# A change to a kernel

A Trainium2 kernel in raw Bass. Each change is traced through the code before it is run; then its result is given, and at the end why.

## The inputs

From the reference program:

~~~python
D_MODEL = 1024
BATCH = 1
SEQ = 256
DEPTH = 2
CHUNK = 128
N_SGU_GROUPS = 8
SGU_WIDTH = D_MODEL
SGU_GROUP = SGU_WIDTH // N_SGU_GROUPS
DIFF_HEAD_DIM = 64
N_DIFF_HEADS = D_MODEL // (2 * DIFF_HEAD_DIM)
DIFF_QK_WIDTH = N_DIFF_HEADS * 2 * DIFF_HEAD_DIM
DIFF_V_WIDTH = N_DIFF_HEADS * 2 * DIFF_HEAD_DIM
Q_BLOCK = 128
ROPE_THETA = 10000.0
N_BRANCH = 2
IN_WIDTH = 2 * SGU_WIDTH + 2 * DIFF_QK_WIDTH + DIFF_V_WIDTH + N_BRANCH * D_MODEL
SPLITS = [SGU_WIDTH, 2 * SGU_WIDTH, 2 * SGU_WIDTH + DIFF_QK_WIDTH,
          2 * SGU_WIDTH + 2 * DIFF_QK_WIDTH,
          2 * SGU_WIDTH + 2 * DIFF_QK_WIDTH + DIFF_V_WIDTH]
D_FF = 2816
ALPHA = (2.0 * DEPTH) ** 0.25
BETA = (8.0 * DEPTH) ** -0.25
LN_EPS = 1e-5
CHUNK_2 = 64
HEAD_DIM = 64
NORM_EPS = 1e-6
D_RWKV = D_MODEL // 2
N_RWKV_HEADS = D_RWKV // HEAD_DIM
D_CONV = D_MODEL // 2
CONV_WIDTH = 31
LORA_DECAY = 64
LORA_ICLR = 64
LORA_GATE = 128
GN_EPS = 1e-5 * HEAD_DIM
CONV_LN_EPS = 1e-5
N_C_LAYERS = DEPTH // 2
def setup_inputs(seed=0):
    out = dict(first_inputs(seed))
    for name, value in second_inputs(seed + 1).items():
        if name != "x":
            out[name + "_2"] = value
    return out
def setup_inputs(seed=0):
    import zlib
    import numpy as np
    out = dict(_drawn_inputs(seed))
    spreads = {}
    factors = {'gate_b': 8.0,
     'sgu_ln_g': 8.0,
     'sgu_ln_b': 8.0,
     'sgu_b': 8.0,
     'diff_ln_g': 8.0,
     'a_lnx_g_2': 4.812,
     'a_lnx_b_2': 3.525,
     'b_ln_g_2': 3.396,
     'b_ln_b_2': 3.613,
     'c_q_norm_g_2': 7.673,
     'c_k_norm_g_2': 8.0}
    for name, (base, spread) in spreads.items():
        noise = np.random.default_rng([zlib.crc32(name.encode()), seed]).standard_normal(out[name].shape)
        drawn = base * np.exp(spread * noise) if base else spread * noise
        out[name] = __import__('jax').numpy.asarray(drawn.astype(out[name].dtype))
    for name, factor in factors.items():
        out[name] = (out[name] * factor).astype(out[name].dtype)
    return out
~~~

## The kernel

This version passes the check below. Parts that the changes do not touch are left out, as marked.

~~~python
import math
from contextlib import ExitStack
import numpy as np
import concourse.bass as bass
import concourse.mybir as mybir
P = 128
T = 256
TB = T // P
D = 1024
KT = D // P
FF = 2816
STEP = 256
STEPS = FF // STEP
BODIES = (STEPS - 3) // 4
# ... lines 15 to 17 left out
UNIT = 2048
# ... lines 19 to 23 left out
HD = 64
# ... lines 25 to 39 left out
class Counts:
    def __init__(self, engine, held):
        self.engine, self.held = engine, held
# ... lines 43 to 45 left out
    def count(self, name, k=1):
        self.seen[name] = self.seen.get(name, 0) + k
    def next(self, name, k=1):
        self.count(name, k)
        return self.so_far(name)
    def hold(self):
        self.engine.sem_inc(self.held, 1)
USED = ("x", "w_in", "gate_b", "sgu_ln_g", "sgu_ln_b", "sgu_w", "sgu_b", "lam", "diff_ln_g", "w_branch", "w_out",
        "ffn_w1", "ffn_w3", "ffn_w2", "ln_g", "ln_b",
        "norm_gains_2", "ffn_w_gate_2", "ffn_w_up_2", "ffn_w_down_2", "a_w_in_2", "a_shift_mu_2",
# ... lines 56 to 58 left out
def program(nc, a, out):
# ... lines 60 to 71 left out
    wf = [sb(f"wf{s}", [P, UNIT])[:, :] for s in range(4)]
# ... lines 73 to 84 left out
    hid = sb("hid", [P, TB, STEP])
    sil = sb("sil", [P, TB, STEP])
# ... lines 87 to 89 left out
    scale = mhalf[:, P:P + 1]
# ... lines 91 to 94 left out
    ssq = sb("ssq", [P, 4])
# ... lines 96 to 109 left out
    for s, (f_at, h_at, l_at) in enumerate(((4096, 6144, 8192), (0, 10240, 12288)), 4):
        wf.append(part(f_at, UNIT))
# ... lines 112 to 125 left out
    rope2 = sil[:, :, :].rearrange("p b n -> p (b n)")
    qh, kh = ([t[:, w, :] for t in (hid, sil)] for w in range(2))
# ... lines 128 to 149 left out
    sumA = wf[5].rearrange("p (j k t) -> p j k t", j=4, k=4)
    sumA_h, sumA_l = (t[5].rearrange("p (j k t) -> p j k t", j=4, k=4) for t in (wh, wl))
    SUM1, SUM2, SUM3, SUM4 = range(4)
    bankX, bankY, bankZ = (bank[i][:, :] for i in (4, 5, 7))
# ... lines 154 to 160 stand in the diff
    new("tr", "xt_hi", "xt_ready", "x_ready", "gen0", "gen1")
    new("var", "rstd", "gains_ld", "dve", "act", "pool")
    new("sgu_ld", "v_ready", "sgw_tr", "sgw_ready", "sgu_mm", "ha_ready")
    new("rope", "rope_tr", "qk_ready")
    new("s_ready0", "s_ready1", "smax", "e_ready", "a_ready", "a_tr", "aT_ready", "o_ready", "o_out")
    new("o_sq", "hb_ready", "gate_on", "m_ready", "small_in", "small_out", "squared", "out_st")
    new("sq", "x_new", "done", "head_var", "head_rstd", "c_ld", "sel_ready", "cumT_ready", "eT1_tr", "eT1_ready")
    new("mu_ld", "ab_ld", "late_ld", "q_ready", "prev0_ld", "prev1_ld", "lmix", "lora_ready", "lora_tr", "loraT_ready", "ups_mm", "za_ready")
    new("sag_ready", "g_ready", "cum_mm", "exp_ready", "tot_mm", "tot_ready", "kk_ready", "k_new", "ab_ready", "rk_ready")
# ... lines 170 to 176 stand in the diff
    def bcast_row(ap, n):
        return bass.AP(tensor=ap.tensor, offset=ap.offset, ap=[[0, P], [1, n]])
    kq, kp = part(0, TB, RW), part(1024, TB, RW)
# ... lines 180 to 213 left out
    gate_up = sil[:, :, :].rearrange("p b n -> p (b n)")
# ... lines 215 to 226 left out
    N_t, D_t, DT_t, Z_t = ([wf[s][:, g * HALF:(g + 1) * HALF].rearrange("p (a t) -> p a t", a=4) for g in range(4)]
# ... lines 228 to 265 left out
    def _(sp):
        c = Counts(sp, SEM["held"])
        def load(s, *pieces, to=None):
            sp.wait_ge(SEM[f"lo{s}"], c.so_far(f"lo{s}"))
            c.count(f"lo{s}")
            for dst, src in pieces:
                sp.dma_start(dst, src).then_inc(SEM[to or f"ld{s}"], 16)
        def rows(w):
            return w.rearrange("(k p) n -> p k n", p=P)
        def up_unit(w1, w3, j, s, h, to=None):
            dst = wf[s].rearrange("p (k n) -> p k n", k=4)
            load(s, *((dst[:, :, m * STEP:(m + 1) * STEP],
                       rows(w)[:, 4 * h:4 * h + 4, ds(j * STEP, STEP)]) for m, w in enumerate((w1, w3))), to=to)
        def up(w1, w3, j, s):
            for h in range(2):
                up_unit(w1, w3, j, s + h, h)
        def down(w2, j, s=2):
            load(s, (wf[s].rearrange("p (k n) -> p k n", k=2), rows(w2[ds(j * STEP, STEP), :])))
        def half_panel(w, col, s, h):
            load(s, (wf[s].rearrange("p (k n) -> p k n", k=4), rows(w)[:, 4 * h:4 * h + 4, ds(col, HALF)]))
# ... lines 286 to 288 left out
        def ffn(w1, w3, w2, led=False, next_led=False, first=False):
            if not led:
                up(w1, w3, 0, 4)
            if not next_led:
                up(w1, w3, 1, 0)
            down(w2, 0)
# ... lines 295 to 297 left out
            for i in range(BODIES):
                ja, jb, jc, jd = range(2 + 4 * i, 6 + 4 * i)
                if i == 0:
                    up_unit(w1, w3, ja, 3, 0)
                    up_unit(w1, w3, ja, 4, 1)
                    down(w2, 1)
                up_unit(w1, w3, jb, 3, 0)
                up_unit(w1, w3, jb, 1, 1)
                down(w2, ja, 0)
                up_unit(w1, w3, jc, 4, 0)
                up_unit(w1, w3, jd, 1, 0, "b12_ld")
# ... lines 309 to 320 stand in the diff
            for dst, src in ((mhalf[:, :], a["c_mhalf"]), (cs, a["c_rope"]), (tri, a["c_tri"]), (laminit, a["c_laminit"]),
                             (negm_f, a["c_negm"]), (identb_f, a["c_identb"])):
                sp.dma_start(dst, src).then_inc(SEM["const_ld"], 16)
        sp.dma_start(ident[:, :], a["c_ident"]).then_inc(SEM["start_ld"], 16)
        sp.dma_start(x[:, :, :], a["x"][0].rearrange("(b p) n -> p b n", p=P)).then_inc(SEM["start_ld"], 16)
        for n in STARTED:
            sp.sem_inc(SEM[n], 1)
        for l in range(DEPTH):
            w1, w3, w2 = (a[n][l] for n in ("ffn_w1", "ffn_w3", "ffn_w2"))
            w_in, w_br, w_out = (a[n][l] for n in ("w_in", "w_branch", "w_out"))
            ffn(w1[0], w3[0], w2[0], first=l == 0)
            for n, pair in enumerate((2, 0, 1, 0, 1, 0, 1, 0, 1, 0, 1, 0, 1)):
# ... lines 333 to 338 left out
            sp.wait_ge(SEM["hb_ready"], c.next("hb_ready", TB))
            up_unit(w1[1], w3[1], 0, 4, 0)
            for p in range(2):
                panel(w_out, p * HALF, p)
            up_unit(w1[1], w3[1], 0, 5, 1)
            ffn(w1[1], w3[1], w2[1], True)
        w1, w3, w2 = a["ffn_w_gate_2"], a["ffn_w_up_2"], a["ffn_w_down_2"]
        ffn(w1[0, 0], w3[0, 0], w2[0, 0])
# ... lines 347 to 350 left out
        load(0, (wf[0].rearrange("p (k n) -> p k n", k=KT), rows(wa)[:, :, 2560:2816]))
# ... lines 352 to 360 left out
        sp.wait_ge(SEM["dt_mm"], c.next("dt_mm", 24))
        up(w1[0, 1], w3[0, 1], 1, 0)
        sp.wait_ge(SEM["y_mm"], c.next("y_mm", TB))
        up(w1[0, 1], w3[0, 1], 0, 4)
        ffn(w1[0, 1], w3[0, 1], w2[0, 1], led=True, next_led=True)
        ffn(w1[1, 0], w3[1, 0], w2[1, 0])
# ... lines 367 to 370 left out
        load(4, (wf[4][:, 0:KT * FOX].rearrange("p (k n) -> p k n", k=KT), rows(wc)[:, :, 4 * D:4 * D + FOX]))
        for col, pair in ((HALF, 0), (D + HALF, 1), (2 * D + HALF, 0), (3 * D, 0), (3 * D + HALF, 1)):
            panel(wc, col, pair)
        for p in range(2):
            panel(a["c_w_out_2"][0], (1 - p) * HALF, p)
        sp.wait_ge(SEM["hb_ready"], c.next("hb_ready", 2 * TB))
        ffn(w1[1, 1], w3[1, 1], w2[1, 1])
        for b in range(TB):
            sp.wait_ge(SEM["done"], c.next("done"))
            sp.dma_start(out[0].rearrange("(b p) n -> p b n", p=P)[:, b, :], x[:, b, :]).then_inc(SEM["out_st"], 16)
        sp.wait_ge(SEM["out_st"], c.next("out_st", 16 * TB))
    @block.gpsimd
    def _(pool):
        c = Counts(pool, SEM["held"])
        def gains_load(*rows_):
            for i, r in enumerate(rows_):
                pool.dma_start(gains[:, i, :], bcast_row(r, D)).then_inc(SEM["gains_ld"], 16)
        def power(dst, src, n, got, to):
            pool.wait_ge(SEM[got], c.next(got))
            pool.tensor_tensor(dst, src, mhalf[:, 0:n], ALU.pow).then_inc(SEM[to], 1)
        def norm(b):
            power(rstd[:, b:b + 1], ve[:, b:b + 1], 1, "var", "rstd")
        def pre_norm(b):
# ... lines 394 to 407 stand in the diff
            pool.wait_ge(SEM["used5"], c.next("used5", 4))
            for dst, src in ((sgu_gb[:, 0, :], bcast_row(a["sgu_ln_g"][l:l + 1, :], D)),
                             (sgu_gb[:, 1, :], bcast_row(a["sgu_ln_b"][l:l + 1, :], D)),
# ... lines 411 to 419 left out
            layer_norm(l, 1)
            new_x()
            c.count("used5", 3)
# ... lines 423 to 428 stand in the diff
                    pre_norm(b)
# ... lines 430 to 437 stand in the diff
            new_x()
        for p in range(2):
            c.count(f"gen{p}", DIFF_GENS[p] * DEPTH)
            c.count(f"s_ready{p}", DHEADS // 2 * DEPTH)
            c.count("qk_ready", 4 * DEPTH)
        mu = a["a_shift_mu_2"]
# ... lines 444 to 450 stand in the diff
        pool.memset(kp[0:1, 0, :], 0.0).then_inc(SEM["pool"], 1)
        pool.dma_start(k_k, bcast_row(a["a_k_k_2"], RW)).then_inc(SEM["mu_ld"], 16)
        for dst, src in ((lora_up[0:64, :], a["a_decay_up_2"][0]),
# ... lines 454 to 461 left out
        for dst, src in ((gate_up, a["a_gate_up_2"][0]), (k_a, bcast_row(a["a_k_a_2"], RW)),
                         (iclr_base, bcast_row(a["a_iclr_base_2"], RW))):
            pool.dma_start(dst, src).then_inc(SEM["ab_ld"], 16)
        shift(kp, kq, "prev1_ld")
        for dst, src in ((convw_rows[0:31, :], a["b_conv_w_2"][0]), (convw_rows[31:32, :], a["b_conv_b_2"]),
                         (mu_r, bcast_row(mu[0:1, 0:RW], RW))):
# ... lines 468 to 473 left out
        for dst, src in ((r_k, bcast_row(a["a_r_k_2"].rearrange("o h n -> o (h n)"), RW)),
                         (conv_g, bcast_row(a["b_ln_g_2"], RW)), (conv_b, bcast_row(a["b_ln_b_2"], RW)),
                         (lnx_g, bcast_row(a["a_lnx_g_2"], RW)), (lnx_b, bcast_row(a["a_lnx_b_2"], RW))):
# ... lines 477 to 492 left out
        power(h_rstd[:, 0:8], h_sum[:, 0:8], 8, "head_var", "head_rstd")
        for b in range(TB):
            norm(b)
# ... lines 496 to 509 stand in the diff
        pool.wait_ge(SEM["used5"], c.next("used5", 7))
        pool.dma_start(sel[0:SEL, :, :], a["c_sel"]).then_inc(SEM["c_ld"], 16)
        head_norms()
        head_norms()
        pool.wait_ge(SEM["c_ld"], c.next("c_ld", 16 * 7))
        copy(selr, sel[0:SEL, :, :]).then_inc(SEM["sel_ready"], 1)
        head_norms()
# ... lines 517 to 522 stand in the diff
    def _(act):
        c = Counts(act, SEM["held"])
        def prep(s, dmas=1):
            act.wait_ge(SEM[f"ld{s}"], c.next(f"ld{s}", 16 * dmas))
            act.wait_ge(SEM[f"used{s}"], c.so_far(f"used{s}"))
            c.count(f"used{s}")
            act.activation(wh[s], wf[s], ACT.Copy).then_inc(SEM[f"hi{s}"], 1)
        def take_x(b, banks=(6, 7)):
            for r in range(2):
                act.wait_ge(SEM["tr"], c.next("tr"))
                act.activation(xTh[:, 4 * r:4 * r + 4, b * P:(b + 1) * P],
                               bank[banks[r]][:, :].rearrange("p (k t) -> p k t", k=4), ACT.Copy).then_inc(SEM["xt_hi"], 1)
        def cast(s, src):
# ... lines 536 to 541 stand in the diff
        def c_silu(to, src):
            act.activation(to[:, 0:STEP], src[:, 0:STEP], ACT.Silu).then_inc(SEM["h_silu"], 1)
        def silus():
            for b in range(TB):
                silu(b, 4 + b)
        def silu(b, bk):
            act.activation(sil[:, b, :], bank[bk][:, 0:STEP], ACT.Silu).then_inc(SEM["h_silu"], 1)
# ... lines 549 to 551 left out
        def take_hidden(b, i):
            act.wait_ge(SEM["ht_tr"], c.next("ht_tr"))
            act.activation(hTh[i][:, :, b * P:(b + 1) * P],
                           bank[6][:, :].rearrange("p (k t) -> p k t", k=2)[:, :, b * P:(b + 1) * P], ACT.Copy)\
               .then_inc(SEM["ht_hi"], 1)
        def square_sum(b):
# ... lines 558 to 561 left out
            for h in range(2):
                act.activation(y[:, b, h * HALF:(h + 1) * HALF], bank[2 * b + h][:, :], ACT.Square,
                               accum_out=ssq[:, 2 * b + h:2 * b + h + 1]).then_inc(SEM["sq"], 1)
        def new_square_sum(b):
            act.wait_ge(SEM["x_new"], c.next("x_new"))
            act.activation(y[:, b, :], x[:, b, :], ACT.Square, accum_out=ssq[:, 2 * b:2 * b + 1]).then_inc(SEM["sq"], 1)
# ... lines 568 to 588 left out
            prep(2)
        def take_both(i, bk=6):
            act.wait_ge(SEM["ht_tr"], c.next("ht_tr"))
# ... lines 592 to 598 stand in the diff
            c.count("used4")
            half = UNIT // 2
            act.activation(wh[4][:, 0:half], wf[4][:, 0:half], ACT.Copy).then_inc(SEM["first_hi"], 1)
            act.activation(wh[4][:, half:UNIT], wf[4][:, half:UNIT], ACT.Copy).then_inc(SEM["hi4"], 1)
# ... lines 603 to 618 left out
        def ffn(before, after):
# ... lines 620 to 623 left out
            for i in range(BODIES):
                if i == 0:
                    prep(1, 2)
                    prep(3, 2)
                    act.wait_ge(SEM["t_made"], c.next("t_made"))
                    cast(5, wf[5])
# ... lines 630 to 637 left out
                    act.wait_ge(SEM["used1"], c.so_far("used1"))
                    silus()
                    prep(1, 2)
# ... lines 641 to 652 stand in the diff
                act.wait_ge(SEM["c_made"], c.next("c_made"))
                c_silu(C11, C11)
# ... lines 655 to 662 stand in the diff
                c_silu(C22, C22)
                prep(1, 2)
                if i < BODIES - 1:
# ... lines 666 to 668 left out
                if i < BODIES - 1:
# ... lines 670 to 672 left out
                act.wait_ge(SEM["c_made"], c.next("c_made"))
# ... lines 674 to 727 left out
        for l in range(DEPTH):
            ffn(LN if l else None, (1, LN))
            if l == 0:
                act.wait_ge(SEM["const_ld"], c.next("const_ld", 16 * 6))
# ... lines 732 to 743 left out
            def take_panel(n):
                for b in range(TB):
                    act.wait_ge(SEM["rope_tr"], c.next("rope_tr"))
                    act.activation(qkT[:, n // 2, 4 * (n % 2):4 * (n % 2) + 4, b * P:(b + 1) * P],
                                   bank[6 + b][:, :].rearrange("p (h t) -> p h t", h=4), ACT.Copy,
                                   scale=HD ** -0.5 if n < 2 else 1.0).then_inc(SEM["qk_ready"], 1)
# ... lines 750 to 754 left out
            evac(3, 1, lambda b, t: act.activation(val[:, b, 0:HALF], t, ACT.Copy))
            take_panel(3)
            preps(1)
            evac(1, 0, lambda b, t: act.activation(val[:, b, HALF:D], t, ACT.Copy))
# ... lines 759 to 767 left out
            def take_turned():
                act.wait_ge(SEM["a_tr"], c.next("a_tr"))
                act.activation(aT, bank[6][:, 0:384].rearrange("p (k t) -> p k t", k=3), ACT.Copy).then_inc(SEM["aT_ready"], 1)
            def take_output(h):
# ... lines 772 to 777 left out
                act.activation(y[:, :, h * P:(h + 1) * P], bank[7][:, 0:T].rearrange("p (b e) -> p b e", b=TB), ACT.Copy)\
                   .then_inc(SEM["o_out"], 1)
                c.count("o_out")
            for h, s in enumerate((2, 3, 0, 1, 2, 3, 2, 3)):
# ... lines 782 to 812 left out
            ffn(LN, (2, LN) if l < DEPTH - 1 else (2, LN_RMS))
        ffn(LN_RMS, (1, RMS))
# ... lines 815 to 817 left out
        for b in range(TB):
            ins = act.activation(glu[:, b, 0:256], bank[2 * b + 1][:, 256:512], ACT.Copy)
# ... lines 820 to 829 left out
        act.activation(loraT, bank[4][:, :].rearrange("p (w t) -> p w t", w=2), ACT.Copy).then_inc(SEM["loraT_ready"], 1)
        act.wait_ge(SEM["used3"], c.so_far("used3"))
        for b in range(TB):
            act.activation(glu[:, b, 256:512], bank[2 * b + 1][:, 0:256], ACT.Copy)
# ... lines 834 to 836 left out
        act.activation(convw, bank[5][:, 0:P].rearrange("p (c j) -> p c j", c=4), ACT.Copy).then_inc(SEM["cw_ready"], 1)
        prep(2)
        def lora_out(b):
# ... lines 840 to 843 left out
            act.activation(g_t[:, b, :], bank[4][:, :], ACT.Copy).then_inc(SEM["g_ready"], 1)
# ... lines 845 to 851 left out
        for b in range(TB):
            act.wait_ge(SEM["cum_mm"], c.next("cum_mm"))
            act.activation(rho[:, b, :], bank[6 + b][:, :], ACT.Exp, scale=DECAY).then_inc(SEM["exp_ready"], 1)
            act.activation(kappa[:, b, :], bank[6 + b][:, :], ACT.Exp, scale=-DECAY).then_inc(SEM["exp_ready"], 1)
        for b in range(TB):
            act.wait_ge(SEM["cum_mm"], c.next("cum_mm"))
            act.activation(alpha[:, b, :], bank[4 + b][:, :], ACT.Exp, scale=DECAY).then_inc(SEM["exp_ready"], 1)
        prep(0)
        prep(1)
        for b in range(TB):
            act.wait_ge(SEM["glu_tr"], c.next("glu_tr"))
            act.activation(gluT[:, :, CONV - 1 + b * P:CONV - 1 + (b + 1) * P],
                           bank[6 + b][:, :].rearrange("p (c t) -> p c t", c=4), ACT.Copy).then_inc(SEM["gluT_ready"], 1)
        act.wait_ge(SEM["tot_mm"], c.next("tot_mm"))
        act.activation(tot_s, bank[4][:, 0:4], ACT.Exp, scale=DECAY).then_inc(SEM["tot_ready"], 1)
        prep(2)
        def take_rows(g, w, bk):
            act.wait_ge(SEM["rows_tr"], c.next("rows_tr"))
            q = 2 * (g % 2)
            act.activation(rows_T[g // 2][:, q:q + 2, w:4:2, :],
                           bank[bk][:, :].rearrange("p (q w t) -> p q w t", q=2, w=2), ACT.Copy).then_inc(SEM["rows_ready"], 1)
        def copied(dst, i, at, got, to):
            act.wait_ge(SEM[got], c.next(got))
            act.activation(dst[merge_group(i)], bank[at + i % 2][:, :].rearrange("p (a t) -> p a t", a=4), ACT.Copy)\
               .then_inc(SEM[to], 1)
        def taken(dst, b, bk, got, to):
            act.wait_ge(SEM[got], c.next(got))
            act.activation(dst[:, b, :], bank[bk][:, :], ACT.Copy).then_inc(SEM[to], 1)
# ... lines 880 to 889 left out
        for g in range(4):
            act.wait_ge(SEM["dt0_mm"], c.next("dt0_mm"))
            act.activation(DT_t[g], bank[first_dt[g]][:, :].rearrange("p (a t) -> p a t", a=4), ACT.Copy).then_inc(SEM["dt0_ready"], 1)
# ... lines 893 to 909 left out
        def out_x(b, r, bk):
            act.wait_ge(SEM["tr"], c.next("tr"))
            act.activation(xTh[:, 4 * r:4 * r + 4, b * P:(b + 1) * P], bank[bk][:, :].rearrange("p (k t) -> p k t", k=4), ACT.Copy)\
# ... lines 913 to 930 left out
        ffn(RMS, (2, RMS))
        ffn(RMS, (1, RMS))
        into_mixer(RMS)
        def norm_in(s, at, half, squares=fsq):
            act.wait_ge(SEM[f"used{s}"], c.so_far(f"used{s}"))
            for b in range(TB):
                ins = act.activation(y[:, b, half * HALF:(half + 1) * HALF], bank[2 * b + at][:, :], ACT.Copy)
# ... lines 938 to 941 left out
        def take_heads(w, half, banks=(6, 7)):
# ... lines 943 to 972 left out
        act.activation(wh[4][:, 0:KT * FOX], wf[4][:, 0:KT * FOX], ACT.Copy).then_inc(SEM["hi4"], 1)
# ... lines 974 to 977 left out
        act.activation(fabs, fabs, ACT.Exp, scale=-1.0).then_inc(SEM["act"], 1)
# ... lines 979 to 981 left out
        evac(3, 0, lambda b, t: act.activation(fval[:, b, 0:HALF], t, ACT.Copy))
# ... lines 983 to 1000 left out
        evac(1, 0, lambda b, t: act.activation(fval[:, b, HALF:D], t, ACT.Copy))
# ... lines 1002 to 1027 left out
        ffn(RMS, None)
        square_sum(1)
    @block.vector
    def _(dve):
        c = Counts(dve, SEM["held"])
        def low(s):
# ... lines 1034 to 1036 left out
            dve.tensor_tensor(wl[s], wf[s], wh[s].bitcast(f32), ALU.subtract).then_inc(SEM[f"lo{s}"], 1)
        def low_of(s, src):
            dve.wait_ge(SEM[f"hi{s}"], c.next(f"hi{s}"))
            c.count(f"used{s}")
            c.count(f"lo{s}")
            dve.tensor_tensor(wl[s], src, wh[s].bitcast(f32), ALU.subtract).then_inc(SEM[f"lo{s}"], 1)
# ... lines 1043 to 1045 left out
        def block_sums():
# ... lines 1047 to 1053 left out
            dve.tensor_tensor(s3, A(0, 0, xTh), A(1, 0, xTh), ALU.subtract)
            settle(dve.tensor_tensor(s4, A(0, 0, xTl), A(1, 0, xTl), ALU.subtract))
            dve.tensor_tensor(s1, s1, s2, ALU.add)
            settle(dve.tensor_tensor(s3, s3, s4, ALU.add))
            settle(dve.tensor_tensor(s2, s1, A(0, 0, xTh), ALU.subtract))
            settle(dve.tensor_tensor(s2, s2, A(0, 0, xTl), ALU.subtract))
            settle(dve.tensor_tensor(s4, A(0, 1, xTh), s2, ALU.subtract))
            dve.tensor_tensor(s4, s4, A(0, 1, xTl), ALU.add).then_inc(SEM["t_made"], 1)
            c.count("t_made")
        def block_of(to, part, bk):
            dve.tensor_tensor(to, part, bk, ALU.add).then_inc(SEM["c_made"], 1)
        def c_gated(to, up, half):
            dve.wait_ge(SEM["h_silu"], c.next("h_silu"))
            dve.scalar_tensor_tensor(to[:, 0:STEP], to[:, 0:STEP], half, up[:, STEP:2 * STEP], ALU.mult, ALU.mult)\
# ... lines 1068 to 1075 left out
        def take_x(b, banks=(6, 7)):
            for r in range(2):
                dve.wait_ge(SEM["xt_hi"], c.next("xt_hi"))
                at = slice(4 * r, 4 * r + 4), slice(b * P, (b + 1) * P)
                dve.tensor_tensor(xTl[:, at[0], at[1]], bank[banks[r]][:, :].rearrange("p (k t) -> p k t", k=4),
                                  xTh[:, at[0], at[1]].bitcast(f32), ALU.subtract).then_inc(SEM["xt_ready"], 1)
                c.count("xt_ready")
        def gated(b, bk, half):
            dve.wait_ge(SEM["h_silu"], c.next("h_silu"))
            return dve.scalar_tensor_tensor(hid[:, b, :], sil[:, b, :], half, bank[bk][:, STEP:2 * STEP], ALU.mult, ALU.mult)
        def take_hidden(b, i):
            dve.wait_ge(SEM["ht_hi"], c.next("ht_hi"))
            at = slice(b * P, (b + 1) * P)
            dve.tensor_tensor(hTl[i][:, :, at], bank[6][:, :].rearrange("p (k t) -> p k t", k=2)[:, :, at],
                              hTh[i][:, :, at].bitcast(f32), ALU.subtract).then_inc(SEM["ht_ready"], 1)
# ... lines 1091 to 1102 left out
        def normalise(dst, src, gb, b, to, meanwhile=None):
            settle(dve.scalar_tensor_tensor(src[:, b, :], src[:, b, :], mv[:, b, 0:1], gb[:, 0, :], ALU.subtract, ALU.mult))
# ... lines 1105 to 1107 left out
            dve.scalar_tensor_tensor(dst[:, b, :], src[:, b, :], rstd[:, b:b + 1], gb[:, 1, :], ALU.mult, ALU.add)\
               .then_inc(SEM[to], 1)
# ... lines 1110 to 1112 left out
        def pre_var(b):
            dve.wait_ge(SEM["sq"], c.next("sq"))
            dve.tensor_scalar(ve[:, b:b + 1], ssq[:, 2 * b:2 * b + 1], 1.0 / D, RMS_EPS, ALU.mult, ALU.add)\
               .then_inc(SEM["pre_var"], 1)
        def pre(b, gain):
            dve.wait_ge(SEM["pre_rstd"], c.next("pre_rstd"))
            dve.scalar_tensor_tensor(y[:, b, :], x[:, b, :], rstd[:, b:b + 1], gain, ALU.mult, ALU.mult)\
               .then_inc(SEM["x_ready"], 1)
        class LayerNorm:
            def __init__(self, then_rms=False):
                self.then_rms, self.last, self.to_rms, self.layer_norm = then_rms, False, then_rms, True
# ... lines 1124 to 1133 left out
            def pre_variance(self, b):
                if self.then_rms:
                    pre_var(b)
            def pre_scaled(self, b):
                if self.then_rms:
                    pre(b, first_gain)
        class RmsNorm:
            def __init__(self, factor, last=False):
                self.factor, self.last, self.to_rms, self.layer_norm = factor, last, not last, False
            def variance(self, b):
# ... lines 1144 to 1146 left out
                settle(dve.tensor_tensor(ssq[:, 2 * b:2 * b + 1], ssq[:, 2 * b:2 * b + 1], ssq[:, 2 * b + 1:2 * b + 2], ALU.add))
                dve.tensor_scalar(ve[:, b:b + 1], ssq[:, 2 * b:2 * b + 1], 1.0 / (D * self.factor ** 2),
# ... lines 1149 to 1158 left out
            def pre_variance(self, b):
                if not self.last:
                    pre_var(b)
            def pre_scaled(self, b):
                if not self.last:
                    pre(b, gains[:, 1, :])
        def take_both(i, bk=6):
            dve.wait_ge(SEM["ht_hi"], c.next("ht_hi"))
            dve.tensor_tensor(hTl[i][:, :, :], bank[bk][:, :].rearrange("p (k t) -> p k t", k=2),
                              hTh[i][:, :, :].bitcast(f32), ALU.subtract).then_inc(SEM["ht_ready"], 1)
        def first_head(half):
            cols = UNIT // 2
            take_x(0)
            dve.wait_ge(SEM["first_hi"], c.next("first_hi"))
            dve.tensor_tensor(wl[4][:, 0:cols], wf[4][:, 0:cols], wh[4][:, 0:cols].bitcast(f32), ALU.subtract)\
               .then_inc(SEM["first_lo"], 1)
# ... lines 1175 to 1177 left out
            dve.tensor_tensor(wl[4][:, cols:UNIT], wf[4][:, cols:UNIT], wh[4][:, cols:UNIT].bitcast(f32), ALU.subtract)\
# ... lines 1179 to 1219 left out
        def ffn(before, after, half, first=False):
# ... lines 1221 to 1224 left out
            for i in range(BODIES):
# ... lines 1226 to 1238 left out
                low(4)
                take_both(1)
                dve.wait_ge(SEM["b12_ld"], c.next("b12_ld", 32))
# ... lines 1242 to 1258 stand in the diff
                block_of(C11, part_1, bankY)
# ... lines 1260 to 1266 stand in the diff
                c_gated(C22, C22, half)
                low(1)
                if i < BODIES - 1:
# ... lines 1270 to 1274 left out
                if i < BODIES - 1:
# ... lines 1276 to 1287 left out
            if after.layer_norm:
# ... lines 1289 to 1308 left out
        def out_of_mixer(norm):
            norm.variance(0)
            norm.scaled(0)
            norm.pre_variance(0)
            norm.pre_scaled(0)
# ... lines 1314 to 1320 stand in the diff
            if l == 0:
                dve.wait_ge(SEM["const_ld"], c.next("const_ld", 16 * 6))
            into_mixer(ln)
# ... lines 1324 to 1362 left out
            settle(dve.tensor_tensor(lam_c[:, 2:3], lam_c[:, 1:2], lam_c[:, 0:1], ALU.subtract))
            settle(dve.tensor_tensor(lam_c[:, 2:3], lam_c[:, 2:3], laminit[:, l, 0:1], ALU.subtract))
# ... lines 1365 to 1383 left out
            def maxima(h):
                dve.wait_ge(SEM[f"s_ready{h % 2}"], c.next(f"s_ready{h % 2}"))
                for j in range(4):
                    at = slice(0, P) if j < 2 else slice(P, P + T)
                    ins = dve.tensor_reduce(att[:, j:j + 1], bank[score_banks[h % 2][j % 2]][:, at], X, ALU.max, negate=True)
# ... lines 1389 to 1409 left out
            for h, s in enumerate((None, None, None, None, 2, 3, 2, 3)):
# ... lines 1411 to 1418 left out
                if s is not None:
# ... lines 1420 to 1473 left out
            ffn(ln, norm, 0.5)
        rms = RmsNorm(0.5)
        c.count("o_ready", 8 * DEPTH)
        ffn(norm, rms, 1.0)
# ... lines 1478 to 1485 left out
        for b in range(TB):
            ins = dve.tensor_tensor(lora_m[:, b, :], bank[2 * b + 1][:, 0:LORA], lora_q[:, b, :], ALU.subtract)
        ins.then_inc(SEM["gen1"], 1)
        def unmixed(dst, mu, at, s=None):
            if s is not None:
# ... lines 1491 to 1495 left out
            for b in range(TB):
                ins = dve.tensor_tensor(dst[:, b, :], bank[2 * b + at][:, :], kq[:, b, :], ALU.subtract)
# ... lines 1498 to 1554 left out
        def masked(dst, bk, mask, got, to):
            dve.wait_ge(SEM[got], c.next(got))
            dve.tensor_tensor(dst, bank[bk][:, :].rearrange("p (a t) -> p a t", a=4), four(mask), ALU.mult).then_inc(SEM[to], 1)
# ... lines 1558 to 1658 left out
        def out_x(b, r, bk):
            dve.wait_ge(SEM["xt_hi"], c.next("xt_hi"))
            at = slice(4 * r, 4 * r + 4), slice(b * P, (b + 1) * P)
            dve.tensor_tensor(xTl[:, at[0], at[1]], bank[bk][:, :].rearrange("p (k t) -> p k t", k=4),
                              xTh[:, at[0], at[1]].bitcast(f32), ALU.subtract).then_inc(SEM["xt_ready"], 1)
# ... lines 1664 to 1707 left out
        def half_x(b, r, bk):
            dve.wait_ge(SEM["xt_hi"], c.next("xt_hi"))
            at = slice(4 * r, 4 * r + 4), slice(b * P, (b + 1) * P)
            dve.tensor_tensor(xTl[:, at[0], at[1]], bank[bk][:, :].rearrange("p (k t) -> p k t", k=4),
                              xTh[:, at[0], at[1]].bitcast(f32), ALU.subtract).then_inc(SEM["xt_ready"], 1)
# ... lines 1713 to 1744 left out
        dve.tensor_tensor(wl[4][:, at], wf[4][:, at], wh[4][:, at].bitcast(f32), ALU.subtract).then_inc(SEM["lo4"], 1)
# ... lines 1746 to 1827 left out
        ffn(full, last, 1.0)
# ... lines 1829 to 1831 left out
    def _(pe):
        c = Counts(pe, SEM["held"])
# ... lines 1834 to 1867 left out
        def turn(b, src, ready, banks=(6, 7)):
# ... lines 1869 to 1881 left out
        def down(s, i, b, ks, first=False, last=False):
            t = slice(b * P, (b + 1) * P)
            for k in ks:
                for n in range(2):
                    r = slice(k * D + n * HALF, k * D + (n + 1) * HALF)
                    ins = three(bank[2 * b + n][:, :], hTh[i][:, k, t], hTl[i][:, k, t], wh[s][:, r], wl[s][:, r],
                                first and k == 0, last and k == 1)
            return ins
# ... lines 1890 to 1895 left out
        def both_down(s, i):
            pe.wait_ge(SEM["ht_ready"], c.next("ht_ready"))
            pe.wait_ge(SEM[f"lo{s}"], c.next(f"lo{s}"))
            for b in range(TB):
                ins = down(s, i, b, (0, 1))
# ... lines 1901 to 1906 left out
        def product(s, lhs, o, start, freed=None):
            pe.wait_ge(SEM[f"lo{s}"], c.next(f"lo{s}"))
            for q, (lh, ll) in enumerate(lhs):
# ... lines 1910 to 1929 left out
        def first_head():
# ... lines 1931 to 1934 left out
            pe.wait_ge(SEM["first_lo"], c.next("first_lo"))
# ... lines 1936 to 1955 left out
            down(2, 1, 0, (0, 1), first=True)
            down(2, 1, 1, (0, 1), first=True).then_inc(SEM["used2"], 1)
            pe.wait_ge(SEM["h_ready"], c.next("h_ready", 2))
            both_hidden()
        def skewed_head(src, ready):
# ... lines 1961 to 1970 left out
            down(2, 1, 0, (0, 1), first=True)
# ... lines 1972 to 1980 left out
            down(2, 1, 1, (0, 1), first=True).then_inc(SEM["used2"], 1)
            hidden(1)
        def ffn(src, ready, nxt):
# ... lines 1984 to 1987 left out
            for i in range(BODIES):
# ... lines 1989 to 2008 left out
                pe.wait_ge(SEM["snap"], c.next("snap"))
# ... lines 2010 to 2013 left out
                pe.wait_ge(SEM["snap"], c.next("snap"))
                product(0, A_sum(SUM1), bankX, False)
                both_down(4, 0)
                pe.wait_ge(SEM["snap"], c.next("snap"))
                product(2, A_sum(SUM4), bankX, False)
                pe.wait_ge(SEM["c_made"], c.next("c_made", 2))
                product(3, A(1, 1), bankZ, False, "used5" if i == BODIES - 1 else None)
                c.count("c_made")
# ... lines 2022 to 2028 left out
            down(2, 0, 0, (0,))
            hidden(0)
            down(2, 0, 0, (1,))
            pe.wait_ge(SEM["ht_ready"], c.next("ht_ready"))
            pe.wait_ge(SEM["lo3"], c.next("lo3"))
            down(3, 1, 0, (0, 1), last=True).then_inc(SEM["half"], 1)
            for h in range(2):
                unit(h, h, 1, bank[5][:, :])
            down(2, 0, 1, (0,))
            hidden(1)
            down(2, 0, 1, (1,)).then_inc(SEM["used2"], 1)
            if nxt is not None:
                turn(0, nxt, "x_ready", (4, 7))
            pe.wait_ge(SEM["ht_ready"], c.next("ht_ready"))
            down(3, 1, 1, (0, 1), last=True).then_inc(SEM["used3"], 1)
# ... lines 2044 to 2064 left out
        def turn_panel(n):
            for b in range(TB):
                pe.wait_ge(SEM["rope"], c.next("rope"))
                if 0 < n < 3:
                    pe.wait_ge(SEM["qk_ready"], c.next("qk_ready"))
                for q in range(4):
# ... lines 2071 to 2077 stand in the diff
            ffn(x, "x_ready" if l else None, x)
            if l == 0:
                pe.wait_ge(SEM["const_ld"], c.next("const_ld", 16 * 6))
# ... lines 2081 to 2197 left out
            ffn(x, "x_ready", x if l < DEPTH - 1 else y)
        c.count("e_ready", 4 * 8 * DEPTH)
        ffn(y, "x_ready", y)
# ... lines 2201 to 2255 left out
        def turn_rows(g, pair, bk):
            for i in range(2):
                q = 2 * (g % 2) + i
                for w, t in enumerate(pair):
# ... lines 2260 to 2308 left out
        def four_products(bk, left, right, to):
            for i in range(4):
                ins = pe.matmul(bank[bk][:, i * P:(i + 1) * P], left[:, i, :], right[:, i, :], start=True, stop=True)
            ins.then_inc(SEM[to], 1)
# ... lines 2313 to 2446 left out
        def turn_heads(half, banks=(6, 7)):
# ... lines 2448 to 2468 left out
        def turn_pairs():
# ... lines 2470 to 2472 left out
            for m, bk, to in ((1, 7, "eT1_tr"), (0, 6, "a_tr")):
                for j in range(3):
                    ins = pe.transpose(bank[bk][:, j * P:(j + 1) * P], fe_t[:, m, j * P:(j + 1) * P], ident[:, :])
                ins.then_inc(SEM[to], 1)
# ... lines 2477 to 2582 left out
    before, up_to = r[:, None] < r[None, :], r[:, None] <= r[None, :]
# ... lines 2584 to 2616 left out
~~~

## The check

Each version is built for the chip and then run in the instruction-level simulator with its race detector on. The run must end, and the outputs must be finite and agree with the reference within bounds. A version can fail by a data race, a semaphore race, a deadlock, NaN or inf, wrong values, a read of memory that it has not written, or a refusal by the build. The simulator fills memory that was never written with NaN and refuses most reads of bytes that still belong to an earlier tile. The race detector takes semaphore waits and drains, with what follows from them, as order. Queue order serves between TensorE's matmuls and transposes, except in the row-tile case below; on another engine it does not order a compute instruction's write after an earlier compute instruction's read, whatever the distance. It also counts as data races, when nothing orders them, two engines on one PSUM bank and 32-partition quadrant, reads included; two matmuls from different row tiles of one tiling mode into one bank and quadrant; and two Pool instructions in which different Q7 cores both read or both write the same 16 partitions, the cores being counted from each operand's start partition. A wait on an engine's compute instruction covers its earlier compute instructions. Most reads of SBUF or PSUM bytes last written under another tensor's name are refused, padding included.

## Change 1, to the kernel above

~~~diff
--- before.py
+++ after.py
@@ -154,7 +154,7 @@
     names = []
     def new(*ns):
         names.extend(ns)
-    new("held", "start_ld", "const_ld", "warm", "zeros", "first_hi", "first_lo", "half", "pre_var", "pre_rstd")
+    new("held", "start_ld", "const_ld", "first_hi", "first_lo", "half", "pre_var", "pre_rstd")
     for s in range(SLOTS):
         new(f"ld{s}", f"hi{s}", f"lo{s}", f"used{s}")
     new("up", "pb", "h_silu", "h_ready", "ht_tr", "ht_hi", "ht_ready")
@@ -170,7 +170,7 @@
     new("cw_tr", "cw_ready", "glu_ready", "glu_tr", "gluT_ready", "conv_done", "convT", "conv_n", "yb_ready", "v_in")
     new("rows_tr", "rows_ready", "gram_mm", "gram_ready", "n_ready", "turned", "z_mm", "zp_ready", "d_mm", "d_ready", "dt_mm", "dt_ready")
     new("w_mm", "w_ready", "u_mm", "u_ready", "s_mm", "state_in", "y_mm", "yc_ready", "yc_sq", "ya_ready")
-    new("b12_ld", "b22_ld", "t_made", "snap", "c_made")
+    new("b12_ld", "b22_ld", "t_made", "snap", "c_made", "t_sum")
     new("made", "gram_made", "d0_ready", "dt0_mm", "dt0_ready", "rk_made", "bonus_done", "post_made")
     SEM = {n: ctx.enter_context(nc.semaphore(n)) for n in names}
     block = ctx.enter_context(nc.Block())
@@ -309,12 +309,16 @@
                 up_unit(w1, w3, jd, 3, 1, "b22_ld")
                 up_unit(w1, w3, jc, 2, 1)
                 sp.wait_ge(SEM["lo3"], c.so_far("lo3"))
+                sp.wait_ge(SEM["act"], c.next("act", 2))
                 down(w2, jb, 4)
                 for n in ("lo0", "lo2", "lo3"):
                     c.count(n)
                 up(w1, w3, jd + 1, 0)
-                down(w2, jc, 4 if i < BODIES - 1 else 5)
+                if i < BODIES - 1:
+                    down(w2, jc, 4)
                 sp.wait_ge(SEM["lo3"], c.so_far("lo3"))
+                if i == BODIES - 1:
+                    down(w2, jc, 5)
                 down(w2, jd, 2)
             down(w2, STEPS - 1, 3)
         def constants_in():
@@ -394,14 +398,30 @@
             power(rstd[:, b:b + 1], ve[:, b:b + 1], 1, "pre_var", "pre_rstd")
         def new_x():
             pool.wait_ge(SEM["x_ready"], c.next("x_ready", TB))
-        def layer_norm(l, i):
+        def weight_sums(w1, w3):
+            def add(j, h, s):
+                pool.wait_ge(SEM["act"], c.next("act"))
+                to = wf[s].rearrange("p (k n) -> p k n", k=4)
+                for m, w in enumerate((w1, w3)):
+                    pool.dma_start(to[:, :, m * STEP:(m + 1) * STEP],
+                                   w.rearrange("(k p) n -> p k n", p=P)[:, 4 * h:4 * h + 4, j * STEP:(j + 1) * STEP],
+                                   accum_op=ALU.add).then_inc(SEM["t_sum"], 16)
+            for i in range(BODIES):
+                add(5 + 4 * i, 1, 1)
+                pool.wait_ge(SEM["t_sum"], c.next("t_sum", 32))
+                add(4 + 4 * i, 1, 5)
+                c.count("t_sum", 32)
+        def layer_norm(l, i, w1=None, w3=None):
             gains_load(a["ln_g"][l, i:i + 1, :], a["ln_b"][l, i:i + 1, :])
+            if w1 is not None:
+                weight_sums(w1, w3)
             for b in range(TB):
                 norm(b)
-        pool.memset(ssq[:, 0:1], 0.0).then_inc(SEM["warm"], 1)
+        pool.memset(ssq[:, 0:1], 0.0).then_inc(SEM["pool"], 1)
+        c.count("pool")
         pool.wait_ge(SEM["const_ld"], c.next("const_ld", 16 * 6))
         for l in range(DEPTH):
-            layer_norm(l, 0)
+            layer_norm(l, 0, a["ffn_w1"][l][0], a["ffn_w3"][l][0])
             new_x()
             gb = a["gate_b"][l]
             gains_load(gb[0:1, :], gb[1:2, :])
@@ -423,6 +443,7 @@
             gains_load(a["ln_g"][l, 2:3, :], a["ln_b"][l, 2:3, :])
             if l == DEPTH - 1:
                 pool.dma_start(first_gain, bcast_row(a["norm_gains_2"][0, 0:1, :], D)).then_inc(SEM["gains_ld"], 16)
+            weight_sums(a["ffn_w1"][l][1], a["ffn_w3"][l][1])
             for b in range(TB):
                 norm(b)
                 if l == DEPTH - 1:
@@ -430,8 +451,10 @@
             new_x()
         g2 = a["norm_gains_2"]
         copy = pool.tensor_copy
-        def two_norms(l, post, pre_l, pre):
+        def two_norms(l, post, pre_l, pre, ffn=None):
             gains_load(g2[l, post:post + 1, :], g2[pre_l, pre:pre + 1, :])
+            if ffn is not None:
+                weight_sums(a["ffn_w_gate_2"][l, ffn], a["ffn_w_up_2"][l, ffn])
             for b in range(TB):
                 norm(b)
                 pre_norm(b)
@@ -444,7 +467,7 @@
         for dst, src in ((mu_lora, bcast_row(mu[0:1, 1536:1792], LORA)), (mu_k, bcast_row(mu[0:1, RW:2 * RW], RW)),
                          (decay_base, bcast_row(a["a_decay_base_2"], RW))):
             pool.dma_start(dst, src).then_inc(SEM["mu_ld"], 16)
-        two_norms(0, 1, 0, 2)
+        two_norms(0, 1, 0, 2, 0)
         pool.dma_start(gflat[:, 0:1538], a["c_masks"]).then_inc(SEM["ab_ld"], 16)
         pool.wait_ge(SEM["used5"], c.next("used5", 4))
         pool.memset(lora_p[0:1, 0, :], 0.0)
@@ -496,14 +519,14 @@
         power(h_rstd[:, 8:16], h_sum[:, 8:16], 8, "head_var", "head_rstd")
         pool.wait_ge(SEM["ya_ready"], c.next("ya_ready", TB))
         two_norms(0, 3, 0, 4)
-        two_norms(0, 5, 1, 0)
+        two_norms(0, 5, 1, 0, 1)
         loads = [(fbias, a["c_forget_bias_2"].rearrange("o d -> d o")), (ones_c, a["c_ones"][0:FOX, 0:1])]
         for w, n in enumerate(("c_q_norm_g_2", "c_k_norm_g_2")):
             for m in range(2):
                 loads.append((qk_gain[m * HD:(m + 1) * HD, w:w + 1], a[n].rearrange("o d -> d o")))
         for dst, src in loads:
             pool.dma_start(dst, src).then_inc(SEM["c_ld"], 16)
-        two_norms(1, 1, 1, 2)
+        two_norms(1, 1, 1, 2, 0)
         def head_norms():
             for b in range(TB):
                 power(frs[:, b, :], fss[:, b, :], 8, "head_var", "head_rstd")
@@ -517,6 +540,7 @@
         head_norms()
         two_norms(1, 3, 1, 4)
         gains_load(g2[1, 5:6, :], g2[1, 5:6, :])
+        weight_sums(a["ffn_w_gate_2"][1, 1], a["ffn_w_up_2"][1, 1])
         for b in range(TB):
             norm(b)
     @block.scalar
@@ -536,6 +560,9 @@
             act.wait_ge(SEM[f"used{s}"], c.so_far(f"used{s}"))
             c.count(f"used{s}")
             act.activation(wh[s], src, ACT.Copy).then_inc(SEM[f"hi{s}"], 1)
+        def negate(to, src):
+            act.activation(to, src, ACT.Copy, scale=-1.0).then_inc(SEM["act"], 1)
+            c.count("act")
         def snapshot(to, s):
             act.wait_ge(SEM[f"used{s}"], c.so_far(f"used{s}"))
             act.activation(to, bankX, ACT.Copy).then_inc(SEM["snap"], 1)
@@ -592,7 +619,7 @@
             act.activation(hTh[i][:, :, :], bank[bk][:, :].rearrange("p (k t) -> p k t", k=2), ACT.Copy)\
                .then_inc(SEM["ht_hi"], 1)
         def first_head():
-            act.wait_ge(SEM["warm"], c.next("warm"))
+            act.wait_ge(SEM["pool"], c.next("pool"))
             act.activation(ssq[:, 1:2], ssq[:, 0:1], ACT.Silu)
             take_x(0)
             act.wait_ge(SEM["ld4"], c.next("ld4", 32))
@@ -641,12 +668,16 @@
                 prep(4, 2)
                 take_both(1)
                 prep(2, 2)
-                act.wait_ge(SEM["t_made"], c.next("t_made", 3))
+                act.wait_ge(SEM["t_made"], c.next("t_made"))
+                negate(wf[1], wf[1])
+                act.wait_ge(SEM["t_made"], c.next("t_made"))
                 cast(3, wf[4])
+                negate(wf[5], wf[4])
                 act.wait_ge(SEM["used1"], c.so_far("used1"))
                 silus()
+                cast(0, wf[0])
+                act.wait_ge(SEM["t_sum"], c.next("t_sum", 32))
                 cast(1, wf[1])
-                cast(0, wf[0])
                 take_both(0)
                 snapshot(part_1, 4)
                 prep(4)
@@ -655,8 +686,8 @@
                 act.wait_ge(SEM["b22_ld"], c.next("b22_ld", 32))
                 cast(2, wf[3])
                 snapshot(part_v, 3)
-                act.wait_ge(SEM["t_made"], c.next("t_made"))
-                cast(3, wf[2])
+                act.wait_ge(SEM["t_sum"], c.next("t_sum", 32))
+                cast(3, wf[5])
                 snapshot(part_5, 0)
                 prep(0, 2)
                 act.wait_ge(SEM["c_made"], c.next("c_made"))
@@ -1242,17 +1273,14 @@
                 dve.wait_ge(SEM["lo0"], c.so_far("lo0"))
                 dve.tensor_tensor(wf[0], wf[1], wf[4], ALU.subtract).then_inc(SEM["t_made"], 1)
                 dve.wait_ge(SEM["b22_ld"], c.next("b22_ld", 32))
-                dve.tensor_tensor(wf[1], wf[3], wf[1], ALU.subtract).then_inc(SEM["t_made"], 1)
-                dve.wait_ge(SEM["t_made"], c.next("t_made", 2))
-                dve.tensor_tensor(wf[4], wf[1], wf[4], ALU.add).then_inc(SEM["t_made"], 1)
+                dve.wait_ge(SEM["t_made"], c.next("t_made"))
+                dve.tensor_tensor(wf[4], wf[3], wf[0], ALU.subtract).then_inc(SEM["t_made"], 1)
                 low(2)
                 both_gated(half)
-                dve.wait_ge(SEM["t_made"], c.next("t_made"))
-                dve.tensor_tensor(wf[2], wf[2], wf[4], ALU.subtract).then_inc(SEM["t_made"], 1)
                 low_of(3, wf[4])
-                low_of(1, wf[1])
                 low_of(0, wf[0])
                 take_both(0)
+                low_of(1, wf[1])
                 dve.wait_ge(SEM["t_made"], c.next("t_made"))
                 dve.wait_ge(SEM["snap"], c.next("snap"))
                 dve.wait_ge(SEM["used2"], c.so_far("used2"))
@@ -1260,7 +1288,7 @@
                 low(4)
                 c_gated(C11, C11, half)
                 low_of(2, wf[3])
-                low_of(3, wf[2])
+                low_of(3, wf[5])
                 dve.wait_ge(SEM["snap"], c.next("snap", 2))
                 block_of(C22, part_5, bankZ)
                 low(0)
@@ -1314,7 +1342,7 @@
             low(0)
             take_x(0)
         norm = None
-        dve.memset(sil[:, 0, 0:P], 0.0).then_inc(SEM["zeros"], 1)
+        dve.memset(sil[:, 0, 0:P], 0.0).then_inc(SEM["first_lo"], 1)
         for l in range(DEPTH):
             ln = LayerNorm()
             ffn(norm, ln, 0.5, l == 0)
@@ -2071,7 +2099,7 @@
                     ins = pe.transpose(bank[6 + b][:, q * P:(q + 1) * P],
                                        y[:, b, (n % 2) * HALF + q * P:(n % 2) * HALF + (q + 1) * P], ident[:, :])
                 ins.then_inc(SEM["rope_tr"], 1)
-        pe.wait_ge(SEM["zeros"], c.next("zeros"))
+        pe.wait_ge(SEM["first_lo"], c.next("first_lo"))
         busy(12, 0, sil[:, 0, 0:P])
         pe.wait_ge(SEM["start_ld"], c.next("start_ld", 16 * 2))
         for l in range(DEPTH):
~~~

### Trace

1. The hunks in order.
- Semaphores: "warm" and "zeros" go, "t_sum" comes. Net count is one less.
- SP ffn: a new wait `act` +2 before `down(w2, jb, 4)`; in the last body `down(w2, jc, 5)` moves after the second `lo3` wait.
- Pool: `weight_sums` issues accumulating DMAs from w1/w3 into wf[1] and wf[5]. It is called inside the norms of seven or eight ffns. The memset of ssq now signals "pool", with `c.count("pool")`.
- ACT: `negate` on wf[1] in place and wf[4] into wf[5]; casts are reordered; `cast(3, wf[5])` replaces wf[2]; `first_head` waits on "pool".
- DVE: `t_made` steps change; `low_of(1)` moves after `take_both(0)`; `low_of(3, wf[5])`. The sil memset signals "first_lo".
- PE: the start wait is on "first_lo".

2. Algebra. Before: wf[0]=wf1−wf4. Let a=ja h1 (slot 4), b=jb h1 (slot 1), d=jd h1 (slot 3, b22), c=jc h1 (slot 2). Old: wf0=b−a; wf1=d−b; wf4=d−b+a; wf2=c−wf4.
But `up_unit(w1, w3, jb, 1, 1)` is followed later by `up_unit(w1, w3, jd, 1, 0, "b12_ld")`, so b at this point is jd h0, and slot 4 is reloaded by `up_unit(w1, w3, jc, 4, 0)`, so a is jc h0. New: wf0=b−a; wf4=d−wf0=d−b+a, equal to before. wf1=−b+(jd h1)=d−b, equal. wf5=−wf4+(jc h1)=c−wf4, equal.
`add(5 + 4*i, 1, 1)`: jd=5+4i, h=1, slot 1. `add(4 + 4*i, 1, 5)`: jc=4+4i, h=1, slot 5. The layout `p (k n)`, k=4, with m*STEP columns matches `up_unit`. The values agree.

3. t_made. Per body DVE increments: wf0 (1), wf4 (2). `block_sums` adds once in all, counted on DVE by `c.count("t_made")` and on ACT by the wait at i==0. Then ACT waits next (wf0 done), negates wf[1], waits next (wf4 done), casts 3 and negates to wf5. DVE waits once after the wf0 subtraction, through `next`, and keeps `dve.wait_ge(SEM["t_made"], c.next("t_made"))` after `low_of(1, wf[1])`. That is 2 per body on both engines. Old DVE counted 2+1+1=4 against 4 increments. The counts balance.

4. The act semaphore. Is `act` used with other owners? Increments by `negate`: 2 per body, BODIES=(11−3)//4=2, 4 per ffn. SP waits next 2 per body. Pool waits one per add, 2 per body. ACT counts its own. Elsewhere ACT increments "act" at `activation(fabs, ...)` in the fox mixer, after prior ffns, and other uses lie in omitted lines. After the fox mixer only one ffn remains, `ffn(w1[1,1]...)`, whose SP and Pool counters must include the mixer's increments. If the mixer raises `act` by m (at least one printed), then SP's `c.next("act", 2)` in the last ffn waits for a value lower by m than the proper one unless its counter has been raised. Before the mixer, 7 ffns give 28. Fox adds m. The last ffn gives 28+m+1... Pool would wait 29, which is satisfied by the mixer's own increment before the negation.

5. Is that closed by any line? The printed Pool lines from the fox part include `head_norms()`, `c_ld`, `copy(selr...)`, `two_norms(1, 3, 1, 4)`, `gains_load`, `weight_sums`. Nothing among them counts "act", and the hunk `@@ -517,6 +540,7 @@` has no count either. SP's last lines: `panel`, `hb_ready`, `ffn(w1[1, 1]...)`, without a count of "act" in print; lines 367 to 370 are left out, and were not changed. They would have had no reason to count "act" on SP in the earlier version, where SP did not wait on it. Pool likewise: omitted lines 468 to 473 and 477 to 492 could wait on act only in the RWKV mixer.

6. Order of ffns against mixers: ffns run 4 in the layers (two per l), then `w1[0,0]`, then the RWKV mixer, `w1[0,1]`, `w1[1,0]`, the fox mixer, `w1[1,1]`. So the last ffn is the eighth. Pool's calls: `layer_norm(l,0,...)` and the second per layer make 4, `two_norms(0,1,0,2,0)`, `two_norms(0,5,1,0,1)`, `two_norms(1,1,1,2,0)`, and the final one: 8, matching. The fabs increment occurs between the seventh and the eighth.

7. Consequence in the eighth ffn. Seven ffns leave 28, plus the fabs increment makes 29 or more. Pool's first `c.next("act")` is 29, already met when `negate(wf[1], wf[1])` has not run. `gains_load` precedes; the Pool thread earlier waits in `two_norms(1, 3, 1, 4)` on `var` and `pre_var` for the norm after the mixer. After that Pool's part in the last ffn begins. Pool then issues the accumulate into wf[1] while SP loads wf[1], PE operands are prepared and `prep(1, 2)` reads it. The accumulate would land before or during the SP loads `up(w1, w3, 1, 0)`, with no wait in between: two writers to wf[1] unordered, and reads by ACT too. Is it possible that wait values 29 have another meaning, if some line resets? No semaphore clear is printed.

8. Does the ACT wait matter with its own `c.count("act")`? ACT's counter only serves ACT waits. If fox contains `act.wait_ge(SEM["act"], c.next("act"))`, the count keeps in step there, which explains `c.count` in `negate`. DVE, if it waits on "act" for fabs (lines 974 to 977, 979 to 981 and the DVE counterpart are left out), would need 28 added; were it not, its wait would pass early. No DVE hunk adds such a count. So either only ACT consumes it, as a same-engine settle, or DVE is also stale. Either way Pool and SP lack the mixer's share.

9. "pool" sharing. Pool memset raises it to 1; Pool counts 1; ACT counts 1 with `next`. Later `memset(kp[0:1...])` raises "pool" again; a Pool waiter stays in step through the count, and an ACT waiter through `next`. A waiter on another engine is not printed. "first_lo": DVE memset raises it to 1, PE waits 1, then `first_head` raises it to 2 and PE waits 2 by `next`. DVE increments both in order, so this closes.

10. wf[5] and the first seven ffns. negate into wf[5] follows cast 5 on ACT at i==0; `low(5)`-style reads by DVE of wf[5] at i==0 come before wf4's `t_made` in DVE order, so ACT's wait covers them. wf[5] underlies sumA only in other views at wh/wl and `part`; the SP `down(w2, jc, 5)` now follows `lo3`, which covers `low_of(3, wf[5])`. ACT's read comes before its hi3, which DVE waited for. wf[1] reload in `up(jd+1, 0)` waits lo1, which follows the accumulate. These close. Pool waiting in `weight_sums` before `norm` does not hold anything back that the ffn needs, since the norm follows the ffn's bodies.

11. Weighing. The early ffns look sound in values and order. In the eighth, Pool's and SP's "act" counts omit at least the printed fabs increment, so the accumulating DMA starts before its negation and meets other writes and reads of wf[1] unordered. The forecast is a data race, found first as such by the detector; wrong values would follow. The residual doubt is a count of "act" in omitted lines.

Verdict before the run: it fails with a data race (chance of passing: 22 in 100).

### Result

The version failed with a data race.

~~~text
RaceCondition: Single-core race (core 0)
WRITE(wf1) without proper synchronization with prior op WRITE(wf1) that updates t_sum to 912, but this WRITE only waited on t_sum >= 896. Both are SDMA packets (numbered per (queue, engine) ring, over the whole run, in the order their producers registered them): prior is packets on SWDGE queue 0 (qPoolDynamic) engines 0,1,2,3,4,5,6,7,8,9,10,11,12,13,14,15 (#131 on engine 0); current is packets on HWDGE queue of SP (qSPDynamicHW) engines 0,1,2,3,4,5,6,7,8,9,10,11,12,13,14,15 (#525 on engine 0): different DMA queues, and nothing but a waited semaphore orders packets across queues. Remedy: wait t [cut]
Prior Instruction I-1412 :  PL DMACopy wait:S[act]>=29 out=[dt.float32@wf1_set:[[2048, 128], [512, 4], [1, 256]]] in=[dt.float32@in_ffn_w_gate_2_set+10093824:[[2816, 128], [360448, 4], [1, 256]]] queue=qPoolDynamic mode=Copy oob_is_err=True cce_op=AluOpType.add single_packet=False ant_dge_precooked=False  update:S[t_sum]+=16
Current Instruction I-1010 :  SP DMACopy wait:S[lo1]>=78 out=[dt.float32@wf1_set:[[2048, 128], [512, 4], [1, 256]]] in=[dt.float32@in_ffn_w_gate_2_set+10093312:[[2816, 128], [360448, 4], [1, 256]]] queue=qSPDynamicHW mode=Copy oob_is_err=True cce_op=AluOpType.bypass single_packet=False ant_dge_precooked=True  update:S[ld1]+=16
  F
~~~

## Trying a fix

Step 7 found it. The prior write, I-1412, is Pool's `add` into wf1 with `act` >= 29, after 28 negations and the `fabs` increment; its `t_sum` 912 is 896 + 16. The current SP load waits `lo1` >= 78. The negations need their own semaphore, whatever the left-out lines count.

~~~diff
--- before.py
+++ after.py
@@ -171,5 +171,5 @@
     new("rows_tr", "rows_ready", "gram_mm", "gram_ready", "n_ready", "turned", "z_mm", "zp_ready", "d_mm", "d_ready", "dt_mm", "dt_ready")
     new("w_mm", "w_ready", "u_mm", "u_ready", "s_mm", "state_in", "y_mm", "yc_ready", "yc_sq", "ya_ready")
-    new("b12_ld", "b22_ld", "t_made", "snap", "c_made", "t_sum")
+    new("b12_ld", "b22_ld", "t_made", "snap", "c_made", "t_sum", "neg_made")
     new("made", "gram_made", "d0_ready", "dt0_mm", "dt0_ready", "rk_made", "bonus_done", "post_made")
     SEM = {n: ctx.enter_context(nc.semaphore(n)) for n in names}
@@ -310,5 +310,5 @@
                 up_unit(w1, w3, jc, 2, 1)
                 sp.wait_ge(SEM["lo3"], c.so_far("lo3"))
-                sp.wait_ge(SEM["act"], c.next("act", 2))
+                sp.wait_ge(SEM["neg_made"], c.next("neg_made", 2))
                 down(w2, jb, 4)
                 for n in ("lo0", "lo2", "lo3"):
@@ -401,5 +401,5 @@
         def weight_sums(w1, w3):
             def add(j, h, s):
-                pool.wait_ge(SEM["act"], c.next("act"))
+                pool.wait_ge(SEM["neg_made"], c.next("neg_made"))
                 to = wf[s].rearrange("p (k n) -> p k n", k=4)
                 for m, w in enumerate((w1, w3)):
@@ -562,6 +562,5 @@
             act.activation(wh[s], src, ACT.Copy).then_inc(SEM[f"hi{s}"], 1)
         def negate(to, src):
-            act.activation(to, src, ACT.Copy, scale=-1.0).then_inc(SEM["act"], 1)
-            c.count("act")
+            act.activation(to, src, ACT.Copy, scale=-1.0).then_inc(SEM["neg_made"], 1)
         def snapshot(to, s):
             act.wait_ge(SEM[f"used{s}"], c.so_far(f"used{s}"))
~~~

Only `negate` raises the new semaphore, twice per body, and SP and Pool each count two per body, so the eighth ffn is ordered like the seven before it. The SP wait had the same slip and is mended with it. `act` returns to its former use in the fox mixer. The semaphore total equals that of the passing kernel. What remains is a fault hidden by this one, for instance a left-out waiter on `pool`, or rounding of the reordered sums. Chance of passing: 86 in 100.

The patched version passed the check.

The run confirms the cause and the mended waits; the patched version was not run on a chip. It cures the fault: Pool and SP now wait for the eighth ffn's own negations. The order is no stricter than intended, and no overlap or part of the change is given up beyond one more semaphore. SP's wait is mended too, but no run tested that line alone. No left-out count of `act` had to be guessed.

## Why change 1 failed

Where every increment is by one, as on `act` here, a wait for at least a count orders a reader after a given increment only if every increment of that semaphore that can land before it is in the waiting engine's count. The mixer's `fabs` increment lands before the eighth ffn's negations and is in neither Pool's nor SP's count. Before the change this was no matter on Pool and SP: the printed lines have neither of them wait on `act`, and no DMA added into wf[1]. The reported SP load fills wf[1] with the jb half and belongs before the accumulate: that half is used, the jd half is loaded into wf[1] and negated, and only then may Pool add. The wait on the negation is what carries this order to Pool. An accumulate let through by the `fabs` increment has no order with the load, whose wait on `lo1` is for an earlier use of the slot and does not cover it.

A chip would be harmed too: the Trainium skill's DMA page says that a plain write which lands between an accumulate's read and its write is lost. The sum could also be made in the wrong order, onto the old contents of wf[1], which the later loads replace.

The trace in hindsight. The forecast of a data race was right, and steps 4, 6 and 7 decided it. Step 7 named `up(w1, w3, 1, 0)` as a colliding load, while the reported one is `up_unit(w1, w3, jb, 1, 1)`.

Step 5, "Nothing among them counts "act"", is false: the listed `weight_sums` counts 4 per ffn, through `c.next("act")`. SP's listed `ffn(w1[1, 1]...)` likewise counts 4, through `c.next("act", 2)`. What is missing is the mixer's share.

Step 3's "`block_sums` adds once in all" holds only within one ffn: the ACT wait at `i == 0` stands inside `ffn`, which runs eight times. The balance is not affected.

Step 10, "wf[5] underlies sumA only in other views at wh/wl and `part`", is false: `sumA = wf[5].rearrange(...)` is a view of wf[5] itself.

Steps 5 and 8 rested partly on left-out lines, and step 10's `low(5)`-style reads were a guess. The patched version does not need the mixer's number of increments, and it leaves the mixer's own waits on `act` as they were before the change.

To carry over. When a change reuses an existing semaphore for new waits, find every increment of it over the whole program, those of other phases included. An increment that a new wait does not count is safe when it is ordered after that wait, or after the increments that the wait counted. Any other can be put in the waiting engine's count, or the new waits can be given a semaphore of their own.
